# A change to a kernel

A Trainium2 kernel in Tile for eight cores. Each change is traced through the code before it is run; then its result is given, and at the end why.

## The inputs

From the reference program:

~~~python
D_MODEL = 2048
BATCH = 1
SEQ = 256
DEPTH = 1
GRID_W = 64
NA_HEAD_DIM = 64
NA_WIDTH = D_MODEL // 2
NA_HEADS = NA_WIDTH // NA_HEAD_DIM
NA_WIN_ROWS = 8
NA_WIN_COLS = 16
HG_KEY_DIM = 128
HG_VAL_DIM = 128
HG_WIDTH = D_MODEL // 2
HG_HEADS = HG_WIDTH // HG_VAL_DIM
HG_KEY_WIDTH = HG_HEADS * HG_KEY_DIM
HG_CHUNK = 64
N_BRANCHES = 2
NORM_EPS = 1e-6
IN_COLS = 4 * NA_WIDTH + 3 * HG_KEY_WIDTH + 2 * HG_WIDTH + N_BRANCHES * D_MODEL
kernel_name = "hybrid_natten_hgrn2_gated_merge_encoder"
_drawn_inputs = setup_float32
def setup_float32(seed: int = 0) -> dict:
    key = jax.random.key(0)
    ks = jax.random.split(key, 11)
    f32 = jnp.float32
    nrm = lambda k, s: jax.random.normal(k, s, f32)
    x = nrm(ks[0], (BATCH, SEQ, D_MODEL))
    norm_pre_w = 1.0 + 0.02 * nrm(ks[1], (DEPTH, D_MODEL))
    w_in = nrm(ks[2], (DEPTH, D_MODEL, IN_COLS)) * D_MODEL ** -0.5
    b_gate = 0.02 * nrm(ks[3], (DEPTH, N_BRANCHES * D_MODEL))
    na_rel_bias = 0.1 * nrm(ks[4], (DEPTH, NA_HEADS, 2 * NA_WIN_ROWS - 1, 2 * NA_WIN_COLS - 1))
    hg_lb_logits = 0.5 * nrm(ks[5], (DEPTH + 1, 2, HG_KEY_WIDTH))
    hg_norm_w = 1.0 + 0.02 * nrm(ks[6], (DEPTH, HG_WIDTH))
    w_branch = nrm(ks[7], (DEPTH, NA_WIDTH + HG_WIDTH, D_MODEL)) * NA_WIDTH ** -0.5
    w_out = nrm(ks[8], (DEPTH, D_MODEL, D_MODEL)) * D_MODEL ** -0.5
    norm_post_w = 1.0 + 0.02 * nrm(ks[9], (DEPTH, D_MODEL))
    return {"x": x, "norm_pre_w": norm_pre_w, "w_in": w_in, "b_gate": b_gate,
            "na_rel_bias": na_rel_bias, "hg_lb_logits": hg_lb_logits, "hg_norm_w": hg_norm_w,
            "w_branch": w_branch, "w_out": w_out, "norm_post_w": norm_post_w}
def setup_float32(seed=0):
    import zlib
    import numpy as np
    out = dict(_drawn_inputs(seed))
    spreads = {}
    factors = {'b_gate': 8.0, 'na_rel_bias': 12.269, 'hg_norm_w': 11.446, 'norm_post_w': 11.275}
    for name, (base, spread) in spreads.items():
        noise = np.random.default_rng([zlib.crc32(name.encode()), seed]).standard_normal(out[name].shape)
        drawn = base * np.exp(spread * noise) if base else spread * noise
        out[name] = __import__('jax').numpy.asarray(drawn.astype(out[name].dtype))
    for name, factor in factors.items():
        out[name] = (out[name] * factor).astype(out[name].dtype)
    return out
def setup_inputs():
    return {k: jnp.asarray(v).astype(jnp.bfloat16) for k, v in setup_float32(0).items()}
~~~

## The kernel

This version passes the check below. Lines that stand in the diff are not repeated here, as marked.

~~~python
from contextlib import ExitStack
import concourse.bass as bass
import concourse.tile as tile
from concourse import mybir
BF = mybir.dt.bfloat16
F32 = mybir.dt.float32
I8 = mybir.dt.int8
ACT = mybir.ActivationFunctionType
ALU = mybir.AluOpType
AX = mybir.AxisListType
GROUP = [list(range(8))]
ALL8 = ("core_a", "core_b", "hbm")
T = 256
D = 2048
KC = 16
EPS = 1e-6
CLAMP = -40.0
def input_shard_spec():
    return {
        "na_rel_bias": (None, ALL8, None, None),
        "hg_lb_logits": (None, None, ALL8),
        "hg_norm_w": (None, ALL8),
        "w_branch": (None, None, ALL8),
        "w_out": (None, None, ALL8),
        "norm_post_w": (None, ALL8),
    }
def kernel(tc, ins, outs):
    nc = tc.nc
    V, S, G, PE, SP = nc.vector, nc.scalar, nc.gpsimd, nc.tensor, nc.sync
    x, w_in = ins["x"], ins["w_in"]
    out = outs[0]
    with tc.tile_pool(name="sb", bufs=1) as sb, tc.tile_pool(
        name="wk", bufs=2
    ) as wk, tc.tile_pool(name="ps", bufs=8, space=bass.MemoryType.PSUM) as ps, ExitStack() as sched:
        def bank(dt=F32):
            return ps.tile([128, 512 if dt == F32 else 1024], dt, name="bank", tag="bank")
        sched.enter_context(tc.manual_schedule())
        epst = sb.tile([128, 1], F32, name="epst")
        G.memset(epst[:], EPS)
        one1 = sb.tile([128, 1], F32, name="one1")
        G.memset(one1[:], 1.0)
# ... lines 42 to 51 stand in the diff
            SP.dma_start(out=xs[tt][:], in_=x[0, tt * 128 : (tt + 1) * 128, :])
        pid = SP.partition_id()
        vpid = V.partition_id()
        vec = sb.tile([KC + 5, 128], BF, name="vec")
        S.dma_start(out=vec[0:KC, :], in_=ins["norm_pre_w"][0, :].rearrange("(k p) -> k p", p=128))
        S.dma_start(out=vec[KC : KC + 4, :], in_=ins["hg_lb_logits"][:, :, :].rearrange("l d p -> (l d) p"))
        S.dma_start(out=vec[KC + 4 : KC + 5, :], in_=ins["hg_norm_w"][:, :])
        def split(name, n):
            return [sb.tile([128, KC // 2, n], BF, name=f"{name}{h}") for h in range(2)]
        def of(t):
            return lambda k: t[k // 8][:, k % 8, :]
        def load_cols(t, base, parts=(0, 1)):
            n = t[0].shape[2]
            for h in parts:
                SP.dma_start(
                    out=t[h][:],
                    in_=w_in[0, h * 1024 : (h + 1) * 1024, bass.ds(pid * n + base, n)].rearrange("(k p) c -> p k c", p=128),
                )
        def load_full(t, src, order=(0, 1)):
            for h in order:
                SP.dma_start(out=t[h][:], in_=src[0, h * 1024 : (h + 1) * 1024, :].rearrange("(k p) c -> p k c", p=128))
        def hold(*tiles):
            for t in tiles:
                G.memset(t[:, 0, 0:1], 0.0)
        def load_na(j):
            SP.dma_start(
                out=w_na[j][:],
                in_=w_in[0, bass.ds((pid % 2) * 1024, 1024), bass.ds((pid // 2) * 1024 + j * 256, 256)].rearrange("(k p) c -> p k c", p=128),
            )
        t_ff, t_fb, t_hq, t_hi, t_hz = (split(n, 128) for n in ("w_ff", "w_fb", "w_hq", "w_hi", "w_hz"))
        t_ga, t_gb, t_wb, t_wo = (split(n, 256) for n in ("w_ga", "w_gb", "wb", "wo"))
        w_ff, w_fb, w_hq, w_hi, w_hz, w_ga, w_gb, wb, wo = (of(t) for t in (t_ff, t_fb, t_hq, t_hi, t_hz, t_ga, t_gb, t_wb, t_wo))
        w_na = [sb.tile([128, 8, 256], BF, name=f"w_na{j}") for j in range(4)]
        load_cols(t_ff, 5120)
        load_na(0)
        load_cols(t_fb, 6144)
        load_na(1)
        load_cols(t_hq, 4096)
        load_na(2)
        load_cols(t_hi, 7168)
        load_na(3)
        load_cols(t_ga, 9216, (0,))
        NBW = 5 * 31 + 64
        nbx = sb.tile([128, 2, NBW], BF, name="nbx")
        nb = sb.tile([128, 2, 6, 64], BF, name="nb")
        for r in range(2):
            SP.dma_start(
                out=nbx[r * 64 : r * 64 + 64, :, :],
                in_=bass.AP(tensor=ins["na_rel_bias"], offset=(5 - r) * 31 - 48, ap=[[1, 64], [465, 2], [1, NBW]]),
            )
# ... lines 102 to 108 stand in the diff
        ones = sb.tile([128, 128], BF, name="ones")
        G.memset(ones[:], 1.0)
        onef = sb.tile([128, 128], F32, name="onef")
        G.memset(onef[:], 1.0)
        z16 = sb.tile([128, 2, 2, T], BF, name="z16")
        G.memset(z16[:], 0.0)
        lf1 = sb.tile([128, 2, 32], F32, name="lf1")
        lf2 = sb.tile([128, 2, 32], F32, name="lf2")
        G.memset(lf1[:], 0.0)
        G.memset(lf2[:], 0.0)
        qz = sb.tile([128, 2, T], BF, name="qz")
        G.memset(qz[:], 0.0)
        mf = sb.tile([128, 2, 2, 16], I8, name="mf")
        mb = sb.tile([128, 2, 2, 16], I8, name="mb")
        for m_, sgn in ((mf, 1), (mb, -1)):
            G.memset(m_[:], 1)
            for b in range(4):
                blk = m_[32 * b : 32 * b + 32, :, :, :]
                G.affine_select(out=blk, in_=blk, pattern=[[0, 2], [16 * sgn, 2], [sgn, 16]], compare_op=ALU.is_ge, fill=0.0, base=0, channel_multiplier=-sgn)
                if sgn == 1:
                    G.affine_select(out=blk, in_=blk, pattern=[[0, 2], [-16, 2], [0, 16]], compare_op=ALU.is_ge, fill=0.0, base=0, channel_multiplier=1)
                else:
                    G.affine_select(out=blk, in_=blk, pattern=[[0, 2], [16, 2], [0, 16]], compare_op=ALU.is_ge, fill=0.0, base=15, channel_multiplier=-1)
        flip = sb.tile([128, 128], BF, name="flip")
        G.memset(flip[:], 0.0)
        for p0 in (0, 64):
            G.memset(flip[p0 : p0 + 64, p0 : p0 + 64], 1.0)
            G.affine_select(out=flip[p0 : p0 + 64, p0 : p0 + 64], in_=flip[p0 : p0 + 64, p0 : p0 + 64], pattern=[[1, 64]], compare_op=ALU.is_equal, fill=0.0, base=-63, channel_multiplier=1)
        mk = sb.tile([128, 6, 64], BF, name="mk")
        G.memset(mk[:], 0.0)
        for p0 in (0, 64):
            lo, hi = mk[p0 : p0 + 64, :, 0:48], mk[p0 : p0 + 64, :, 16:64]
            G.affine_select(out=lo, in_=lo, pattern=[[0, 6], [1, 48]], compare_op=ALU.is_ge, fill=-1e30, base=-55, channel_multiplier=1)
            G.affine_select(out=hi, in_=hi, pattern=[[0, 6], [-1, 48]], compare_op=ALU.is_ge, fill=-1e30, base=54, channel_multiplier=-1)
        xT = sb.tile([128, KC, T], BF, name="xT")
        ss = sb.tile([128, 2, 2], F32, name="ss")
        rs = sb.tile([128, 2], F32, name="rs")
        vecf = sb.tile([128, KC + 5], F32, name="vecf")
        npwf = vecf
        zz = sb.tile([128, 512], BF, name="zz")
        V.memset(zz[:], 0.0)
        pwm = bank()
        for _ in range(5):
            PE.matmul(pwm[:], lhsT=zz[:, 0:128], rhs=zz[:], start=True, stop=True)
        def sumsq(tt, cut):
            junk = sb.tile([128, D], BF, name=f"junk{tt}")
            S.activation(out=junk[:, 0:cut], in_=xs[tt][:, 0:cut], func=ACT.Square, accum_out=ss[:, tt, 0:1])
# ... lines 156 to 163 stand in the diff
            for kk in range(4):
                k = b * 4 + kk
                PE.transpose(ptv[b][:, kk, tt * 128 : tt * 128 + 128], xs[tt][:, k * 128 : (k + 1) * 128], ident[:])
        def xevac(b, nv):
            k0 = b * 4
            V.tensor_tensor(
                out=xT[:, k0 : k0 + nv, :], in0=ptv[b][:, 0:nv, :],
# ... lines 171 to 179 stand in the diff
        rsqrt(rs[:], rs[:], 1.0 / D)
        xevac(1, 2)
        xevac(2, 3)
        xevac(3, 2)
        xTh = sb.tile([128, 8, T], BF, name="xTh")
        V.tensor_copy(xTh[:], xT[:, bass.ds((vpid % 2) * 8, 8), :])
        dg = sb.tile([128, 2, 128], F32, name="dg")
# ... lines 187 to 197 stand in the diff
        def proj(dst, w):
            for tt in range(2):
                for k in range(KC):
                    PE.matmul(dst[:, tt * 128 : tt * 128 + 128], lhsT=xT[:, k, tt * 128 : tt * 128 + 128], rhs=w(k), start=(k == 0), stop=(k == KC - 1))
        oEa = [sb.tile([128, 8, 128], BF, name=f"oEa{tt}") for tt in range(2)]
        oEb = sb.tile([128, 8, T], BF, name="oEb")
        yE = [[sb.tile([128, 8, 128], BF, name=f"yE{tt}{c}") for c in range(2)] for tt in range(2)]
        zE = [[sb.tile([128, 8, 128], BF, name=f"zE{tt}{n}") for n in range(2)] for tt in range(2)]
        sE = [sb.tile([128, 8, 2], BF, name=f"sE{tt}") for tt in range(2)]
        ra = sb.tile([128, 8, T], BF, name="ra")
        bufs = oEa + [oEb] + yE[0] + yE[1] + zE[0] + zE[1] + sE + [ra]
        with tc.collective(replica_groups=GROUP, shared_outs=[t[:] for t in bufs], sems=len(bufs)) as cc:
            used = []
            def gather(dst, src, **pat):
                sem = cc.sems[len(used)]
                used.append(sem)
                inc = cc.remote_dma_broadcast_einops(dst, src, remote_sem=sem, **(pat or {"repeat": "R p f -> S p R f"}))
                cc.wait_inc(sem, inc, acquire=[dst])
            dl = sb.tile([128, 2, 2], F32, name="dl")
            V.tensor_tensor(out=dl[:, 0, :], in0=vecf[:, KC + 2 : KC + 4], in1=vecf[:, KC : KC + 2], op=ALU.subtract)
            V.tensor_tensor(out=dl[:, 1, :], in0=vecf[:, KC : KC + 2], in1=vecf[:, KC + 2 : KC + 4], op=ALU.subtract)
            S.activation(out=dl[:], in_=dl[:], func=ACT.Exp)
            lb2 = sb.tile([128, 2, 2], F32, name="lb2")
            V.tensor_scalar(out=lb2[:], in0=dl[:], scalar1=1.0, scalar2=None, op0=ALU.add)
            V.reciprocal(out=lb2[:], in_=lb2[:])
            lnol = sb.tile([128, 2], F32, name="lnol")
            S.activation(out=lnol[:], in_=lb2[:, 1, :], func=ACT.Ln)
            qk = sb.tile([128, 3, T], F32, name="qk")
            ZW = 264
            Z = sb.tile([128, 2, ZW], F32, name="Z")
            V.memset(Z[:, :, 0:1], 0.0)
            zt = Z[:]
            def forget(d, pf):
                fl = wk.tile([128, T], F32, name="fl")
                V.tensor_tensor(out=fl[:], in0=pf[:, 0:T], in1=rrow[:], op=ALU.mult)
                V.tensor_scalar(out=fl[:], in0=fl[:], scalar1=CLAMP, scalar2=None, op0=ALU.max)
                e = wk.tile([128, T], F32, name="e")
                S.activation(out=e[:], in_=fl[:], func=ACT.Exp, scale=-1.0)
                l1 = wk.tile([128, T], F32, name="l1")
                S.activation(out=l1[:], in_=e[:], func=ACT.Ln, bias=one1[:, 0:1])
                l2 = wk.tile([128, T], F32, name="l2")
                S.activation(out=l2[:], in_=e[:], func=ACT.Ln, scale=lb2[:, 0, d : d + 1], bias=one1[:, 0:1])
                V.tensor_tensor_scan(out=Z[:, d, 1 : 1 + T], data0=l2[:], data1=l1[:], initial=0.0, op0=ALU.add, op1=ALU.subtract)
                G.tensor_tensor(out=fl[:], in0=fl[:], in1=l1[:], op=ALU.add)
                S.activation(out=qk[:, 2 * d, :], in_=fl[:], func=ACT.Exp, scale=-1.0, bias=lnol[:, d : d + 1])
            def zap(off, dims):
                return bass.AP(tensor=zt.tensor, offset=zt.offset + off, ap=[list(zt.ap[0])] + dims)
            def rel(dst, blk, ref):
                n = T // blk
                V.tensor_tensor(
                    out=dst.rearrange("p d (n b) -> p d n b", b=blk),
                    in0=zap(1, [[ZW - 1, 2], [blk, n], [1, blk]]),
                    in1=zap(ref, [[ZW, 2], [blk, n], [0, blk]]),
                    op=ALU.subtract)
            lvl, dvs = {}, {}
            def level_a(B):
                dv = sb.tile([128, 2, T], F32, name=f"dv{B}")
                dvs[B] = dv
                rel(dv[:], 2 * B, B)
                dvv = dv[:].rearrange("p d (n h b) -> p (d n) h b", h=2, b=B)
                S.activation(out=dvv[:, :, 0, :], in_=dvv[:, :, 0, :], func=ACT.Exp, scale=-1.0)
                S.activation(out=dvv[:, :, 1, :], in_=dvv[:, :, 1, :], func=ACT.Exp, scale=1.0)
            def level_b(B):
                dv5 = dvs[B][:].rearrange("p d (n h b) -> p d n h b", h=2, b=B)
                q5 = qk[:].rearrange("p d (n h b) -> p d n h b", h=2, b=B)
                if B > 16:
                    L = sb.tile([128, 2, T], BF, name=f"L{B}")
                    L5 = L[:].rearrange("p d (n h b) -> p d n h b", h=2, b=B)
                    V.tensor_tensor(out=L5[:, :, :, 0, :], in0=dv5[:, :, :, 0, :], in1=q5[:, 0:2, :, 0, :], op=ALU.mult)
                    G.tensor_tensor(out=L5[:, :, :, 1, :], in0=dv5[:, :, :, 1, :], in1=q5[:, 1:3, :, 1, :], op=ALU.mult)
                    lvl[B] = L
                else:
                    zv = z16[:].rearrange("p d w (n h b) -> p d w n h b", h=2, b=16)
                    for d in range(2):
                        V.tensor_tensor(out=zv[:, d, d, :, 0, :], in0=dv5[:, d, :, 0, :], in1=q5[:, d, :, 0, :], op=ALU.mult)
                        G.tensor_tensor(out=zv[:, d, 1 - d, :, 1, :], in0=dv5[:, d, :, 1, :], in1=q5[:, d + 1, :, 1, :], op=ALU.mult)
            def level_mm(B):
                L = lvl[B]
                for n in range(T // (2 * B)):
                    lo, mid, hi = n * 2 * B, n * 2 * B + B, (n + 1) * 2 * B
                    for d in range(2):
                        s0, s1 = (lo, mid) if d == 0 else (mid, hi)
# ... lines 280 to 285 stand in the diff
                    if dd and between:
                        between()
# ... lines 288 to 314 stand in the diff
            level_a(16)
            pv = bank()
            proj(pv, w_hi)
            dm = sb.tile([128, 2, T], F32, name="dm")
            rel(dm[:], 16, 8)
            V.tensor_scalar(out=dm[:], in0=dm[:], scalar1=-80.0, scalar2=80.0, op0=ALU.max, op1=ALU.min)
            ep = sb.tile([128, 2, T], F32, name="ep")
            en = sb.tile([128, 2, T], F32, name="en")
            S.activation(out=ep[:], in_=dm[:], func=ACT.Exp)
            S.activation(out=en[:], in_=dm[:], func=ACT.Exp, scale=-1.0)
            level_b(32)
            level_b(16)
            lq = sb.tile([128, 2, T], BF, name="lq")
            lk = sb.tile([128, 2, T], BF, name="lk")
            V.tensor_tensor(out=lq[:, 0, :], in0=ep[:, 0, :], in1=qk[:, 1, :], op=ALU.mult)
            G.tensor_tensor(out=lk[:, 1, :], in0=ep[:, 1, :], in1=qk[:, 2, :], op=ALU.mult)
            V.tensor_tensor(out=lk[:, 0, :], in0=en[:, 0, :], in1=qk[:, 0, :], op=ALU.mult)
# ... lines 332 to 351 stand in the diff
                    c0 = a * 128 + b * 32
                    o = slice(b * 32, b * 32 + 32)
                    for d in range(2):
                        PE.matmul(ppv[o, a, c0 : c0 + 32], lhsT=z16[:, d, 0, c0 : c0 + 32], rhs=z16[:, d, 1, c0 : c0 + 32], start=(d == 0), stop=(d == 1))
            for a in range(2):
                for b in range(4):
                    c0 = a * 128 + b * 32
                    o = slice(b * 32, b * 32 + 32)
                    for d in range(2):
                        PE.matmul(plv[o, d, a, :], lhsT=lk[:, d, c0 : c0 + 32], rhs=lq[:, d, c0 : c0 + 32], start=True, stop=True)
            gt = sb.tile([128, 2, 2, T], F32, name="gt")
            def gate_mm(pg, c, wg, h):
                for k in range(8 * h, 8 * h + 8):
# ... lines 365 to 372 stand in the diff
            pT = sb.tile([128, 2, T], BF, name="pT")
            S.copy(pT[:, 0, :], ppv[:, 0, :])
            S.copy(pT[:, 1, :], ppv[:, 1, :])
            V.copy_predicated(lf1[:].rearrange("p a t -> p (a t)"), mf[:].rearrange("p a h t -> p (a h t)"), plv[:, 0, :, :].rearrange("p a t -> p (a t)"))
            V.copy_predicated(lf2[:].rearrange("p a t -> p (a t)"), mb[:].rearrange("p a h t -> p (a h t)"), plv[:, 1, :, :].rearrange("p a t -> p (a t)"))
            V.tensor_tensor(out=lf1[:], in0=lf1[:], in1=lf2[:], op=ALU.add)
            def diag(ap, b, width):
                return bass.AP(tensor=ap.tensor, offset=ap.offset + b * 32, ap=[list(ap.ap[0]), [T + 128, 2], [1, 32]])
            for b in range(4):
                o = slice(b * 32, b * 32 + 32)
                V.tensor_tensor(out=diag(pT[o, :, :], b, T), in0=diag(ppv[o, :, :], b, T), in1=lf1[o, :, :], op=ALU.add)
            po = bank()
            for st in range(2):
                PE.matmul(po[:, 0:T], lhsT=hv[:, st, :], rhs=pT[:, st, :], start=(st == 0), stop=(st == 1))
            osq = sb.tile([128, T], BF, name="osq")
            S.activation(out=osq[:], in_=po[:, 0:T], func=ACT.Square)
            ob = sb.tile([128, T], F32, name="ob")
            V.tensor_copy(ob[:], po[:, 0:T])
            for h in range(2):
                G.tensor_tensor(
                    out=nb[:, h, :, :], in0=bass.AP(tensor=nbx[:].tensor, offset=nbx[:].offset + h * NBW, ap=[list(nbx[:].ap[0]), [31, 6], [1, 64]]),
                    in1=mk[:], op=ALU.add)
# ... lines 395 to 422 stand in the diff
                spv = sp[:].rearrange("p (h t) -> p h t", t=T)
                sps.append(spv)
                for h in range(2):
                    PE.matmul(spv[:, h, :], lhsT=qz[:, h, qt * 128 : qt * 128 + 128], rhs=kT[:], start=True, stop=False)
                    PE.matmul(spv[:, h, :], lhsT=flip[:], rhs=nb[:, h, 2 - 2 * qt : 6 - 2 * qt, :].rearrange("p j c -> p (j c)"), start=False, stop=True)
            pw = bank()
# ... lines 429 to 444 stand in the diff
                sm = wk.tile([128, 2], F32, name="sm")
                pes.append(pe)
# ... lines 447 to 499 stand in the diff
                for c in range(2):
                    py = bank()
                    pyv = py[:, 0:256].rearrange("p (b t) -> p b t", b=2)
                    yg = wk.tile([128, 2, 128], F32, name="yg")
# ... lines 504 to 520 stand in the diff
                    pzz = bank()
                    for c in range(2):
                        for r in range(8):
                            PE.matmul(pzz[:, 0:128], lhsT=yE[tt][c][:, r, :], rhs=wo(2 * r + c)[:, n * 128 : n * 128 + 128], start=(c == 0 and r == 0), stop=(c == 1 and r == 7))
# ... lines 525 to 551 stand in the diff
                    for n in range(2):
                        PE.matmul(pxv[:, :, n, :], lhsT=dz[:], rhs=zE[tt][n][:, r : r + 2, :], start=False, stop=(n == 1))
                    v = f[:, r : r + 2, :].rearrange("p r c -> p (r c)")
                    S.copy(v, px[tt][i][:])
                    put(tt, v, r * 256)
                for n in range(2):
                    cs = slice(n * 128, n * 128 + 128)
                    V.tensor_scalar(out=f[:, 0:4, cs], in0=zE[tt][n][:, 0:4, :], scalar1=sst[tt][:, 0:1], scalar2=None, op0=ALU.mult)
                for r in (0, 2):
                    v = f[:, r : r + 2, :].rearrange("p r c -> p (r c)")
                    V.tensor_tensor(out=v, in0=v, in1=xs[tt][:, r * 256 : (r + 2) * 256], op=ALU.add)
                    put(tt, v, r * 256)
                if tt == 0:
                    sst[1] = rstd(1)
~~~

## The check

Each version is built for the chip and then run in the instruction-level simulator with its race detector on. The run must end, and the outputs must be finite and agree with the reference within bounds. A version can fail by a data race, a semaphore race, a deadlock, NaN or inf, wrong values, a read of memory that it has not written, or a refusal by the build. The simulator fills memory that was never written with NaN and refuses most reads of bytes that still belong to an earlier tile. Tile gives a tile its slot at its first write; tiles of one tag take their slots in the order in which the code first writes them, while other ready work may be reordered; a deadlock over slots is found when the kernel is built.

## Change 1, to the kernel above

~~~diff
--- before.py
+++ after.py
@@ -42,10 +42,6 @@
         def rsqrt(dst, src, scale):
             S.activation(out=dst, in_=src, func=ACT.Ln, scale=scale, bias=epst[:, 0:1])
             S.activation(out=dst, in_=dst, func=ACT.Exp, scale=-0.5)
-        def sigmoid_clamped(dst, zc):
-            S.activation(out=dst, in_=zc, func=ACT.Exp, scale=-1.0)
-            S.activation(out=dst, in_=dst, func=ACT.Ln, bias=one1[:, 0:1])
-            S.activation(out=dst, in_=dst, func=ACT.Exp, scale=-1.0)
         S.preload_act_table_set("natural_log_exp_and_others")
         xs = [sb.tile([128, D], BF, name=f"xs{tt}") for tt in range(2)]
         for tt in range(2):
@@ -102,7 +98,7 @@
         bg = sb.tile([4, 128], BF, name="bg")
         for b in range(2):
             SP.dma_start(out=bg[2 * b : 2 * b + 2, :], in_=ins["b_gate"][0, bass.ds(pid * 256 + 2048 * b, 256)].rearrange("(c p) -> c p", p=128))
-        load_cols(t_hz, 8192, (0,))
+        load_cols(t_hz, 8192)
         ident = sb.tile([128, 128], BF, name="ident")
         G.memset(ident[:], 1.0)
         G.affine_select(out=ident[:], in_=ident[:], pattern=[[-1, 128]], compare_op=ALU.is_equal, fill=0.0, base=0, channel_multiplier=1)
@@ -156,8 +152,6 @@
             V.scalar_tensor_tensor(out=junk[:, cut:D], in0=xs[tt][:, cut:D], scalar=1.0, in1=xs[tt][:, cut:D], op0=ALU.mult, op1=ALU.mult, accum_out=ss[:, tt, 1:2])
         pnw = bank(BF)
         sumsq(0, 1024)
-        PE.transpose(pnw[:, 0 : KC + 5], vec[:], ident[0 : KC + 5, 0 : KC + 5])
-        V.tensor_copy(vecf[:], pnw[:, 0 : KC + 5])
         pts = [bank(BF) for _ in range(4)]
         ptv = [p[:].rearrange("p (k t) -> p k t", t=T) for p in pts]
         def xpose(tt, b):
@@ -171,9 +165,12 @@
                 in1=bass.AP(tensor=npwf[:].tensor, offset=npwf[:].offset + k0, ap=[list(npwf[:].ap[0]), [1, nv], [0, T]]), op=ALU.mult)
             for kk in range(nv, 4):
                 S.activation(out=xT[:, k0 + kk, :], in_=ptv[b][:, kk, :], func=ACT.Copy, scale=npwf[:, k0 + kk : k0 + kk + 1])
-        for tt in range(2):
-            for b in range(4):
-                xpose(tt, b)
+        for b in range(4):
+            xpose(0, b)
+        PE.transpose(pnw[:, 0 : KC + 5], vec[:], ident[0 : KC + 5, 0 : KC + 5])
+        V.tensor_copy(vecf[:], pnw[:, 0 : KC + 5])
+        for b in range(4):
+            xpose(1, b)
         sumsq(1, 1280)
         xevac(0, 3)
         V.tensor_tensor(out=rs[:], in0=ss[:, :, 0], in1=ss[:, :, 1], op=ALU.add)
@@ -187,11 +184,19 @@
         for tt in range(2):
             V.tensor_scalar(out=dg[:, tt, :], in0=ident[:], scalar1=rs[:, tt : tt + 1], scalar2=None, op0=ALU.mult)
         rrow = sb.tile([128, T], F32, name="rrow")
+        scs = sb.tile([128, 8], F32, name="scs")
+        G.memset(scs[:], 1.0)
+        G.memset(scs[:, 0:2], 0.125)
+        G.memset(scs[:, 6:8], 0.5)
+        scl = sb.tile([128, 1], F32, name="scl")
+        V.tensor_copy(scl[:], scs[:, bass.ds(vpid, 1)])
+        rrq = sb.tile([128, T], F32, name="rrq")
         def rrow_mm():
             pr = bank()
             for tt in range(2):
                 PE.matmul(pr[:, tt * 128 : tt * 128 + 128], lhsT=onef[:], rhs=dg[:, tt, :], start=True, stop=True)
             S.copy(rrow[:], pr[:, 0:T])
+            S.activation(out=rrq[:], in_=pr[:, 0:T], func=ACT.Copy, scale=scl[:, 0:1])
         def projT(dst, w, c0=0):
             for k in range(KC):
                 PE.matmul(dst, lhsT=w(k)[:, c0 : c0 + 128], rhs=xT[:, k, :], start=(k == 0), stop=(k == KC - 1))
@@ -280,6 +285,8 @@
                         t0, t1 = (mid, hi) if d == 0 else (lo, mid)
                         PE.matmul(ppv[s0 % 128 : s0 % 128 + B, s0 // 128, t0:t1], lhsT=L[:, d, s0:s1], rhs=L[:, d, t0:t1], start=True, stop=True)
             pa = sb.tile([128, 8, T], BF, name="pa")
+            def na_evac(j, pb, dd):
+                V.tensor_tensor(out=pa[:, 2 * j + dd, :], in0=pb[dd][:, (0 if pb[0] is not pb[1] else dd * T) :][:, 0:T], in1=rrq[:], op=ALU.mult)
             def na_part(j, between=None, split=False):
                 pb = [bank(), bank()] if split else [bank()] * 2
                 for dd in range(2):
@@ -288,27 +295,27 @@
                     c0 = 0 if split else dd * T
                     for k in range(8):
                         PE.matmul(pb[dd][:, c0 : c0 + T], lhsT=w_na[j][:, k, dd * 128 : dd * 128 + 128], rhs=xTh[:, k, :], start=(k == 0), stop=(k == 7))
-                if split:
-                    S.copy(pa[:, 2 * j, :], pb[0][:, 0:T])
-                    V.tensor_copy(pa[:, 2 * j + 1, :], pb[1][:, 0:T])
-                else:
-                    S.copy(pa[:, 2 * j : 2 * j + 2, :].rearrange("p d t -> p (d t)"), pb[0][:])
+                return pb
             pf0 = bank()
             projT(pf0[:, 0:T], w_ff)
-            na_part(0, rrow_mm)
+            pb0 = na_part(0, rrow_mm)
             forget(0, pf0)
             pf1 = bank()
             projT(pf1[:, 0:T], w_fb)
+            na_evac(0, pb0, 0)
+            na_evac(0, pb0, 1)
             forget(1, pf1)
-            na_part(1)
+            pb1 = na_part(1)
             pq = bank()
             projT(pq[:, 0:T], w_hq)
             level_a(128)
             level_a(64)
             V.tensor_tensor(out=qk[:, 1, :], in0=pq[:, 0:T], in1=rrow[:], op=ALU.mult)
             level_b(128)
+            na_evac(1, pb1, 0)
             level_a(32)
-            na_part(2)
+            na_evac(1, pb1, 1)
+            pb2 = na_part(2)
             pp = bank()
             ppv = pp[:].rearrange("p (a t) -> p a t", t=T)
             level_b(64)
@@ -332,20 +339,25 @@
             V.tensor_tensor(out=lq[:, 1, :], in0=en[:, 1, :], in1=qk[:, 1, :], op=ALU.mult)
             hv = sb.tile([128, 2, 128], BF, name="hv")
             for tt in range(2):
-                V.tensor_scalar(out=hv[:, tt, :], in0=pv[:, tt * 128 : tt * 128 + 128], scalar1=rs[:, tt : tt + 1], scalar2=None, op0=ALU.mult)
+                S.activation(out=hv[:, tt, :], in_=pv[:, tt * 128 : tt * 128 + 128], func=ACT.Copy, scale=rs[:, tt : tt + 1])
+            for dd in range(2):
+                na_evac(2, pb2, dd)
             for B in (128, 64):
                 level_mm(B)
             pl = bank()
             plv = pl[:, 0:128].rearrange("p (v a t) -> p v a t", v=2, a=2)
-            na_part(3, split=True)
+            pb3 = na_part(3, split=True)
+            for dd in range(2):
+                na_evac(3, pb3, dd)
             gather(ra[:], pa[:], rearrange="R p s f -> s p R f")
-            hold(t_hz[1])
-            load_cols(t_hz, 8192, (1,))
+            hold(t_ga[1])
             load_cols(t_ga, 9216, (1,))
             load_cols(t_gb, 9216 + 2048)
             load_full(t_wb, ins["w_branch"], (1, 0))
             wpost = sb.tile([128, 256], BF, name="wpost")
             SP.dma_start(out=wpost[:], in_=bass.AP(tensor=ins["norm_post_w"], offset=0, ap=[[0, 128], [1, 256]]))
+            load_full(t_wo, ins["w_out"], (0,))
+            G.tensor_scalar(out=wpost[:], in0=wpost[:], scalar1=0.5, scalar2=None, op0=ALU.mult)
             level_mm(32)
             for a in range(2):
                 for b in range(4):
@@ -365,8 +377,8 @@
                     PE.matmul(pg[:, 0:T], lhsT=wg(k)[:, c * 128 : c * 128 + 128], rhs=xT[:, k, :], start=(k == 0), stop=(k == KC - 1))
             def gate_pre(b, c, pg):
                 V.tensor_tensor(out=gt[:, b, c, :], in0=pg[:, 0:T], in1=rrow[:], op=ALU.mult)
-            def gate_clamp(b, c):
-                V.tensor_scalar(out=gt[:, b, c, :], in0=gt[:, b, c, :], scalar1=bgf[:, 2 * b + c : 2 * b + c + 1], scalar2=CLAMP, op0=ALU.add, op1=ALU.max)
+            def gate_tanh(b, c):
+                S.activation(out=gt[:, b, c, :], in_=gt[:, b, c, :], func=ACT.Tanh, scale=0.5, bias=bgf[:, 2 * b + c : 2 * b + c + 1])
             pga = [bank(), bank()]
             gate_mm(pga[0], 0, w_ga, 0)
             gate_mm(pga[1], 1, w_ga, 0)
@@ -395,28 +407,33 @@
             bgf = sb.tile([128, 4], F32, name="bgf")
             pbg = bank(BF)
             PE.transpose(pbg[:, 0:4], bg[:], ident[0:4, 0:4])
-            V.tensor_copy(bgf[:], pbg[:, 0:4])
+            V.tensor_scalar(out=bgf[:], in0=pbg[:, 0:4], scalar1=0.5, scalar2=None, op0=ALU.mult)
             pz = bank()
-            projT(pz[:, 0:T], w_hz)
+            def hz_mm(k0, k1):
+                for k in range(k0, k1):
+                    PE.matmul(pz[:, 0:T], lhsT=w_hz(k), rhs=xT[:, k, :], start=(k == 0), stop=(k == KC - 1))
+            hz_mm(0, 8)
             pn = bank()
             PE.matmul(pn[:, 0:T], lhsT=ones[:], rhs=osq[:], start=True, stop=True)
+            hz_mm(8, KC)
             rb = sb.tile([128, T], F32, name="rb")
             rsqrt(rb[:], pn[:, 0:T], 1.0 / 128)
+            S.preload_act_table_set("exp_and_others")
             zz2 = sb.tile([128, 2, T], F32, name="zz2")
             sg2 = sb.tile([128, 2, T], F32, name="sg2")
             za, zb, sga, sgb = zz2[:, 0, :], zz2[:, 1, :], sg2[:, 0, :], sg2[:, 1, :]
             oTb = sb.tile([128, T], BF, name="oTb")
-            qks = sb.tile([128, 2, T], F32, name="qks")
             ras = ra[:].rearrange("p (s m) t -> p s m t", m=2)
             kT = sb.tile([128, T], BF, name="kT")
-            V.tensor_tensor(out=qks[:], in0=ras[:, 0:2, 0, :], in1=ras[:, 0:2, 1, :], op=ALU.add)
-            V.tensor_tensor(out=kT[:], in0=qks[:, 1, :], in1=rrow[:], op=ALU.mult)
-            for h in range(2):
+            def qadd(h):
                 hs = slice(h * 64, h * 64 + 64)
-                V.scalar_tensor_tensor(out=qz[hs, h, :], in0=qks[hs, 0, :], scalar=0.125, in1=rrow[hs, :], op0=ALU.mult, op1=ALU.mult)
+                V.tensor_tensor(out=qz[hs, h, :], in0=ras[hs, 0, 0, :], in1=ras[hs, 0, 1, :], op=ALU.add)
+            qadd(0)
+            V.tensor_tensor(out=kT[:], in0=ras[:, 1, 0, :], in1=ras[:, 1, 1, :], op=ALU.add)
+            qadd(1)
             G.tensor_tensor(out=za, in0=ras[:, 3, 0, :], in1=ras[:, 3, 1, :], op=ALU.add)
-            G.tensor_tensor(out=za, in0=za, in1=rrow[:], op=ALU.mult)
-            V.tensor_tensor(out=zb, in0=pz[:, 0:T], in1=rrow[:], op=ALU.mult)
+            V.scalar_tensor_tensor(out=zb, in0=pz[:, 0:T], scalar=0.5, in1=rrow[:], op0=ALU.mult, op1=ALU.mult)
+            gate_mm(pga[0], 0, w_ga, 1)
             sps = []
             for qt in range(2):
                 sp = bank()
@@ -429,16 +446,16 @@
             for kt in range(2):
                 for m in range(2):
                     PE.matmul(pw[:, kt * 128 : kt * 128 + 128], lhsT=ras[:, 2, m, kt * 128 : kt * 128 + 128], rhs=ident[:], start=(m == 0), stop=(m == 1))
-            for c in range(2):
-                gate_mm(pga[c], c, w_ga, 1)
-            PTs = []
-            mxs, pes, sms = [], [], []
+            gate_mm(pga[1], 1, w_ga, 1)
+            pgb = [bank(), bank()]
+            for h in range(2):
+                gate_mm(pgb[0], 0, w_gb, h)
+            mxs, pes, sms, dqs = [], [], [], []
             for qt in range(2):
                 mx = wk.tile([128, 2], F32, name="mx")
                 V.tensor_reduce(out=mx[:], in_=sps[qt], axis=AX.X, op=ALU.max, negate=True)
                 mxs.append(mx)
             V.tensor_tensor(out=ob[:], in0=ob[:], in1=rb[:], op=ALU.mult)
-            V.tensor_scalar(out=zz2[:], in0=zz2[:], scalar1=CLAMP, scalar2=None, op0=ALU.max)
             V.scalar_tensor_tensor(out=ob[:], in0=ob[:], scalar=vecf[:, KC + 4 : KC + 5], in1=zb, op0=ALU.mult, op1=ALU.mult)
             for qt in range(2):
                 pe = wk.tile([128, 2, T], BF, name="pe")
@@ -447,53 +464,49 @@
                 sms.append(sm)
                 for h in range(2):
                     S.activation(out=pe[:, h, :], in_=sps[qt][:, h, :], func=ACT.Exp, bias=mxs[qt][:, h : h + 1], accum_out=sm[:, h : h + 1])
-            sigmoid_clamped(sg2[:], zz2[:])
+            S.activation(out=sg2[:], in_=zz2[:], func=ACT.Tanh)
+            gate_pre(0, 0, pga[0])
+            gate_tanh(0, 0)
             av = sb.tile([128, 2, 128], BF, name="av")
-            for kt in range(2):
-                V.tensor_scalar(out=av[:, kt, :], in0=pw[:, kt * 128 : kt * 128 + 128], scalar1=rs[:, kt : kt + 1], scalar2=None, op0=ALU.mult)
+            V.tensor_copy(av[:], pw[:, 0:T].rearrange("p (k d) -> p k d", k=2))
+            gate_pre(0, 1, pga[1])
+            gate_tanh(0, 1)
+            PTs = []
             for qt in range(2):
                 V.reciprocal(out=sms[qt][:], in_=sms[qt][:])
+                dq = wk.tile([128, 2, 128], BF, name="dq")
                 for h in range(2):
-                    V.tensor_scalar(out=pes[qt][:, h, :], in0=pes[qt][:, h, :], scalar1=sms[qt][:, h : h + 1], scalar2=None, op0=ALU.mult)
-            for c in range(2):
-                gate_pre(0, c, pga[c])
-            pgb = [bank(), bank()]
-            gate_mm(pgb[0], 0, w_gb, 0)
-            oTa = [sb.tile([128, 128], BF, name=f"oTa{tt}") for tt in range(2)]
-            for qt in range(2):
-                ptb = bank(BF)
-                ptv = ptb[:, 0:512].rearrange("p (h a t) -> p h a t", h=2, t=128)
+                    V.tensor_scalar(out=dq[:, h, :], in0=ident[:], scalar1=sms[qt][:, h : h + 1], scalar2=None, op0=ALU.mult)
+                ptb = bank()
+                ptv = ptb[:].rearrange("p (h a t) -> p h a t", h=2, t=128)
                 for h in range(2):
                     for kt in range(2):
-                        PE.transpose(ptv[:, h, kt, :], pes[qt][:, h, kt * 128 : kt * 128 + 128], ident[:])
-                PT = wk.tile([128, 2, 2, 128], BF, name="PT")
+                        PE.matmul(ptv[:, h, kt, :], lhsT=pes[qt][:, h, kt * 128 : kt * 128 + 128], rhs=dq[:, h, :], start=True, stop=True)
+                PTs.append((wk.tile([128, 2, 2, 128], BF, name="PT"), ptv))
+            for PT, ptv in PTs:
                 V.tensor_copy(PT[:], ptv)
-                PTs.append(PT)
-            gate_mm(pgb[0], 0, w_gb, 1)
-            V.tensor_tensor(out=oTb[:], in0=ob[:], in1=sgb, op=ALU.mult)
+            gate_mm(pgb[1], 1, w_gb, 0)
+            V.scalar_tensor_tensor(out=oTb[:], in0=sgb, scalar=1.0, in1=ob[:], op0=ALU.add, op1=ALU.mult)
             gather(oEb[:], oTb[:])
-            V.tensor_tensor(out=za, in0=za, in1=sga, op=ALU.mult)
-            for c in range(2):
-                gate_clamp(0, c)
-            sigmoid_clamped(gt[:, 0, :, :], gt[:, 0, :, :])
+            V.scalar_tensor_tensor(out=za, in0=sga, scalar=1.0, in1=za, op0=ALU.add, op1=ALU.mult)
+            oTa = [sb.tile([128, 128], BF, name=f"oTa{tt}") for tt in range(2)]
             for tt in range(2):
                 ts = slice(tt * 128, tt * 128 + 128)
                 poa = bank()
                 for h in range(2):
                     for kt in range(2):
-                        PE.matmul(poa[:, h * 128 : (h + 1) * 128], lhsT=av[:, kt, :], rhs=PTs[tt][:, h, kt, :], start=(kt == 0), stop=(kt == 1))
+                        PE.matmul(poa[:, h * 128 : (h + 1) * 128], lhsT=av[:, kt, :], rhs=PTs[tt][0][:, h, kt, :], start=(kt == 0), stop=(kt == 1))
                 for h in range(2):
                     hs = slice(h * 64, h * 64 + 64)
                     V.tensor_tensor(out=oTa[tt][hs, :], in0=poa[hs, h * 128 : (h + 1) * 128], in1=za[hs, ts], op=ALU.mult)
                 gather(oEa[tt][:], oTa[tt][:])
-            hold(t_wo[0])
-            load_full(t_wo, ins["w_out"])
-            for h in range(2):
-                gate_mm(pgb[1], 1, w_gb, h)
+            hold(t_wo[1])
+            load_full(t_wo, ins["w_out"], (1,))
+            gate_mm(pgb[1], 1, w_gb, 1)
             for c in range(2):
                 gate_pre(1, c, pgb[c])
-                gate_clamp(1, c)
-                sigmoid_clamped(gt[:, 1, c, :], gt[:, 1, c, :])
+                gate_tanh(1, c)
+            S.preload_act_table_set("natural_log_exp_and_others")
             yT = [[sb.tile([128, 128], BF, name=f"yT{tt}{c}") for c in range(2)] for tt in range(2)]
             for tt in range(2):
                 ts = slice(tt * 128, tt * 128 + 128)
@@ -504,17 +517,20 @@
                     for b in (1, 0):
                         for r in range(8):
                             PE.matmul(pyv[:, b, :], lhsT=wb(b * 8 + r)[:, c * 128 : c * 128 + 128], rhs=oEb[:, r, ts] if b else oEa[tt][:, r, :], start=(r == 0), stop=(r == 7))
-                    V.tensor_tensor(out=yg[:], in0=pyv, in1=gt[:, :, c, ts], op=ALU.mult)
+                    V.scalar_tensor_tensor(out=yg[:], in0=gt[:, :, c, ts], scalar=1.0, in1=pyv, op0=ALU.add, op1=ALU.mult)
                     V.tensor_tensor(out=yT[tt][c][:], in0=yg[:, 0, :], in1=yg[:, 1, :], op=ALU.add)
                     gather(yE[tt][c][:], yT[tt][c][:])
+            px = [[bank(), bank()] for _ in range(2)]
+            for tt in range(2):
+                for i in range(2):
+                    PE.matmul(px[tt][i][:], lhsT=ident[:], rhs=xs[tt][:, 1024 + i * 512 : 1536 + i * 512], start=True, stop=False)
             def rstd(tt):
                 sst = wk.tile([128, 1], F32, name="sst")
                 V.tensor_reduce(out=sst[:], in_=sE[tt][:, :, :], axis=AX.XY, op=ALU.add)
-                rsqrt(sst[:], sst[:], 1.0 / D)
+                rsqrt(sst[:], sst[:], 0.25 / D)
                 return sst
             sst = [None, None]
             for tt in range(2):
-                sz = wk.tile([128, 2], F32, name="sz")
                 szb = wk.tile([128, 2], BF, name="szb")
                 zm = [wk.tile([128, 128], BF, name=f"zm{n}") for n in range(2)]
                 for n in range(2):
@@ -525,27 +541,19 @@
                     junk2 = wk.tile([128, 128], BF, name="junk2")
                     if n == 0:
                         V.tensor_tensor(out=zm[n][:], in0=pzz[:, 0:128], in1=wpost[:, n * 128 : n * 128 + 128], op=ALU.mult)
-                    S.activation(out=junk2[:], in_=pzz[:, 0:128], func=ACT.Square, accum_out=sz[:, n : n + 1])
+                        gather(zE[tt][0][:], zm[0][:])
+                    S.activation(out=junk2[:], in_=pzz[:, 0:128], func=ACT.Square, accum_out=szb[:, n : n + 1])
                     if n == 1:
+                        gather(sE[tt][:], szb[:])
                         V.tensor_tensor(out=zm[n][:], in0=pzz[:, 0:128], in1=wpost[:, n * 128 : n * 128 + 128], op=ALU.mult)
-                    if n == 0:
-                        gather(zE[tt][0][:], zm[0][:])
-                        if tt == 1:
-                            sst[0] = rstd(0)
-                V.tensor_tensor(out=szb[:, 0:1], in0=sz[:, 0:1], in1=sz[:, 1:2], op=ALU.add)
-                V.scalar_tensor_tensor(out=szb[:, 1:2], in0=sz[:, 0:1], scalar=sz[:, 1:2], in1=szb[:, 0:1], op0=ALU.add, op1=ALU.subtract)
-                gather(sE[tt][:], szb[:])
-                gather(zE[tt][1][:], zm[1][:])
-            px = [[bank(), bank()] for _ in range(2)]
-            for tt in range(2):
-                for i in range(2):
-                    PE.matmul(px[tt][i][:], lhsT=ident[:], rhs=xs[tt][:, 1024 + i * 512 : 1536 + i * 512], start=True, stop=False)
+                        gather(zE[tt][1][:], zm[1][:])
+            sst[0] = rstd(0)
             def put(tt, v, c0):
                 SP.dma_start(out=out[0, tt * 128 : (tt + 1) * 128, c0 : c0 + 512], in_=v)
             for tt in range(2):
                 f = sb.tile([128, 8, 256], BF, name=f"f{tt}")
                 dz = wk.tile([128, 128], BF, name="dz")
-                V.tensor_scalar(out=dz[:], in0=ident[:], scalar1=sst[tt][:, 0:1], scalar2=None, op0=ALU.mult)
+                S.activation(out=dz[:], in_=ident[:], func=ACT.Copy, scale=sst[tt][:, 0:1])
                 for i in range(2):
                     r = 4 + 2 * i
                     pxv = px[tt][i][:].rearrange("p (r n c) -> p r n c", r=2, n=2)
~~~

### Trace

1. The hunks in order:
- `sigmoid_clamped` is removed.
- `t_hz` is loaded whole at the start.
- The `pnw` transpose and the `vecf` copy move behind `xpose(0, b)`.
- `scs`, `scl` and `rrq` are new.
- `na_part` returns its banks, and `na_evac` multiplies by `rrq` into `pa`.
- `hv` moves to ScalarE.
- `hold(t_ga[1])` replaces the hold on `t_hz[1]`. `t_wo[0]` loads earlier, and `wpost` is halved in place on GpSimd.
- The gates use Tanh, `bgf` is halved, and `pz` accumulates in two parts.
- `qks` goes, and `qadd` and `kT` read `ra` directly.
- `pgb` moves up, `dq` is new, and `ptb` becomes an F32 bank.
- `t_wo[1]` is held and loaded late.
- `yg` uses (gt+1)·py, `px` is opened early, and `rstd` scales by 0.25/D.
- `szb` takes accumulator outputs directly, and `dz` moves to ScalarE.

2. Does any reader meet `vecf` too early? Its write, `V.tensor_copy(vecf[:], pnw[:, 0 : KC + 5])`, stands before `xevac(0, 3)`, `dl` and the `hg_norm_w` read at column 20. `pnw` is now first written after the four `pts`. That gives pwm, pts0-3, pnw: six of eight slots, nothing waiting. This closes.

3. Is `rrq` ready, with the right factor? The weight slice takes columns `(pid // 2) * 1024` and rows `(pid % 2) * 1024`, so cores 0,1 hold q, 2,3 k, 4,5 v, 6,7 z. `scs` is 0.125 at 0:2, 1.0 at 2:6, 0.5 at 6:8; `scl` picks column `vpid`. `rrq` is written in `rrow_mm`, called inside `na_part(0, rrow_mm)`, ahead of `na_evac(0, pb0, 0)` in the code. Its ScalarE read of `pr` follows the `rrow` copy on the same engine. Writers precede readers.

4. `na_evac` indices: unsplit, j=0 dd=1 reads columns 256:512 of one bank into `pa[:, 1, :]`; split, j=3 dd=1 reads `pb[1]` columns 0:256 into `pa[:, 7, :]`. The trips j=0..3 fill all eight rows before `gather(ra[:], pa[:]...)`. One input is in PSUM and one in SBUF, as the Trainium skill's PSUM page permits for VectorE (at most one tensor input from PSUM).

5. Attention algebra: q carries 0.125·r, k carries r, and both core halves are summed by `qadd` and `kT`. v carries r along tokens in the transposed layout, so `av` rightly loses its `rs` factor. `qadd` writes `qz[hs, h, :]` from the same partitions; the other half keeps the GpSimd zeros. `dq` is diag(1/sum), so `lhsT=pes`, `rhs=dq` gives sum over q of pe[q,k]·dq[q,t], the normalised transpose. The `ptb` view spans 2·2·128 = 512 F32 columns, exactly one bank, and each of the four groups starts and stops alone.

6. Gates: sigmoid(x) = 0.5·(1+tanh(x/2)). `zb` is z/2, `ob` is multiplied by it, then by (1+tanh): z·sigmoid(z). `za` is z/2 from the 0.5 in `scs`, giving the same form. Do the merge gates leave a factor of two? `gate_tanh` uses scale 0.5 with halved `bgf`, so `yT` and `pzz` are doubled. `wpost` is halved, restoring `zm`. The squares are four times larger and `rsqrt(sst[:], sst[:], 0.25 / D)` undoes that inside the Ln, before eps. The factors cancel everywhere.

7. Activation tables: the last Ln before the switch is `rsqrt(rb[:], ...)`, and `S.preload_act_table_set("exp_and_others")` follows. Until the second preload the printed work is Exp and Tanh. The Trainium skill's ScalarE page lists tanh in the `exp_and_others` set. `rstd` needs Ln and stands after `S.preload_act_table_set("natural_log_exp_and_others")`; the last `gate_tanh(1, c)` stands before it. Tanh saturates, so losing the clamp brings no inf.

8. PSUM slots from the projection: first writes run pf0, pb0, pr, pf1, pb1, pq, pb2, then pv and pp, then pb3 twice, pl. pr takes pwm's slot, pf1 takes pnw's, released by the `vecf` copy, and pb1, pq and pb2 take slots of pts, released by `xevac`. At pb3 the live ones are at most pv, pp, pb2 plus two, and pb2's `na_evac` precedes in VectorE order. Later, pga0, pga1, pz, pn, sp0, sp1, pw, pgb0 make exactly eight. Can `ptb` stall forever? pn is freed by `rsqrt(rb)` and pz by `zb`, both earlier in code and fed by earlier matmuls. pgb1 is first written after both `ptb`; pga are read by `gate_pre(0, c)` ahead of `dq`. No cycle forms.

9. Tail slots: four `px` banks stay live to the end, first written after the four `py`. `py` depends on the gathers, its VectorE reader on `gt` too, and its readers precede `px`. The four remaining slots rotate through the four `pzz`. An open group in `px` is in its own bank; its first matmul covers all 512 columns with start=True, so the later start=False matmuls add.

10. Split groups: `hz_mm(0, 8)` opens `pz`, `pn` uses another bank, `hz_mm(8, KC)` closes at k=15. `pga` and `pgb` halves each cover k=0..7 then 8..15. `t_ga[1]` and `t_gb` are loaded before these reads in the code; `t_wo[0]` and `t_wo[1]` are both loaded before `pzz`. The holds write one column which the DMA then overwrites, a tracked write-after-write.

11. `G.tensor_scalar(out=wpost[:], ...)` waits on a DMA behind `t_wb` on SP. Apart from earlier DMAs, SP's predecessors need only the `hold` memset, earlier on GpSimd. It costs delay to the `nb` adds, with no wait in the reverse direction on printed lines.

12. Semaphores: `bufs` has 2+1+4+4+2+1 = 14 entries. Gathers: ra, oEb, two oEa, four yE, and per `tt` zE0, sE, zE1, in all 14, one semaphore each. `sE` is sent after both Squares in the code, and `zm[n]` is written before each send.

13. Is `accum_out=szb[:, n : n + 1]` in BF harmful? Earlier the sum went through F32 `sz` and a high/low split. The ScalarE tables page says the accumulator adds fp32 results along the free dim, so only the final value rounds. Sixteen partials, each off by at most 2^-9 relative, move the norm by under 0.2%. A builder check on such an output dtype is conceivable; the Trainium skill does not say that one exists for this instruction. It stays the residual risk.

14. Space: `qks` (2 KiB) and `sz` leave; `rrq` (1 KiB), `dq` (two of 512 B), `scs` and `scl` arrive. Growth is negligible.

15. Forecast: every factor moved cancels and every new name is written before use. The riskiest new access is the bf16 accumulator output; numerically it closes by fp32 accumulation with one rounding, and only a builder refusal would overturn that. A pass is expected.

Verdict before the run: it passes the check (chance of passing: 77 in 100).

### Result

The version was refused by the build.

~~~text
ValueError: Not accumulating in float32! This might be a precision bug. Fix or silence `with nc.allow_low_precision(reason=...):`
~~~

## Trying a fix

Step 13 already located the fault: the message's "Not accumulating in float32!" is the builder refusing `accum_out=szb[:, n : n + 1]`, where `szb` is BF. The Squares need an F32 accumulator tile again; one rounding copy into `szb` keeps the single send without the removed high/low split.

~~~diff
--- before.py
+++ after.py
@@ -532,4 +532,5 @@
             sst = [None, None]
             for tt in range(2):
+                sz = wk.tile([128, 2], F32, name="sz")
                 szb = wk.tile([128, 2], BF, name="szb")
                 zm = [wk.tile([128, 128], BF, name=f"zm{n}") for n in range(2)]
@@ -543,6 +544,7 @@
                         V.tensor_tensor(out=zm[n][:], in0=pzz[:, 0:128], in1=wpost[:, n * 128 : n * 128 + 128], op=ALU.mult)
                         gather(zE[tt][0][:], zm[0][:])
-                    S.activation(out=junk2[:], in_=pzz[:, 0:128], func=ACT.Square, accum_out=szb[:, n : n + 1])
+                    S.activation(out=junk2[:], in_=pzz[:, 0:128], func=ACT.Square, accum_out=sz[:, n : n + 1])
                     if n == 1:
+                        V.tensor_copy(szb[:], sz[:])
                         gather(sE[tt][:], szb[:])
                         V.tensor_tensor(out=zm[n][:], in0=pzz[:, 0:128], in1=wpost[:, n * 128 : n * 128 + 128], op=ALU.mult)
~~~

Every printed `accum_out` then lands in F32, and the reductions `mx` and `sst` are F32 already. Both columns of `sz` are written before the copy, and the copy before the send; VectorE waits only for ScalarE's second Square, which needs nothing behind the copy. The two `sz` slots add 16 bytes per partition. The refusal stopped the build, so a fault over slots, space or values may still be hidden; the sixteen rounded partials stay well inside a coarse bound. Chance of passing: 84 in 100.

The patched version passed the check.

The run confirms that the float32 accumulator output satisfies the build and that no second fault was hidden; it was not run on a chip. The patch cures the fault for the check. It gives up the direct write into `szb`: `sz` returns, with one `V.tensor_copy` per `tt` before `gather(sE[tt][:], szb[:])`, while the high/low split stays removed. The 16 bytes for `sz` are its data alone, without slot padding. The message also names `nc.allow_low_precision`, which would silence the refusal and keep the bf16 output.

## Why change 1 failed

The builder refuses an `S.activation` whose `accum_out` is not float32, unless it stands inside `nc.allow_low_precision(reason=...)`; the rule comes from the message. Before the change `sz` met it, and `szb` was filled by instructions without an accumulator output. The arithmetic was sound: the Trainium skill's page on ScalarE activation tables says the accumulator adds fp32 results, so each of sixteen non-negative partials is rounded once, and the patched version still sends them in bf16.

On a chip. The build refuses this version, so no program exists and nothing reaches a chip.

The trace in hindsight. Step 13 reached the right operand and then closed it on numerical harmlessness and on the absence of a stated dtype rule. The check's own list counts a refusal by the build as a failure. The step's own doubt, set beside the BF declaration of `szb`, should have lowered the forecast, because numerical harmlessness says nothing about what the builder accepts. Step 15 repeated the error by treating the refusal as a remote residual.

Step 13's 2^-9 is also wrong: bf16 keeps eight significant bits, so rounding to nearest is off by up to 2^-8. The sum of squares can move by about 0.4%, and the inverse root by about half of that, so the step's figure of under 0.2% for the norm still holds.

Step 8 leaves `po` and `pbg` out of its slot list. `po` is allocated after `pga` and before `pz`, and `pbg` just before `pz`, so "exactly eight" is a count of selected banks and not a full walk. The patched version has the same PSUM allocations and built, so no deadlock followed.

To carry over. When a change redirects an activation's `accum_out` to another tile, check that tile's dtype: this builder by default refuses an activation's accumulator output that is not float32, even where the precision is sufficient. Accumulate into an F32 tile and round in a separate copy.
